# Hybrid linear-attention block with squared-ReLU MLP and gated per-layer embedding

A Trainium2 kernel in Tile, and a series of changes to it. Each change is traced through the code, then its result is given.

Each float32 operand of `project` and `product` is held as two F32R halves, a rounded high part and a remainder, and `product` issues three matmuls per 128-row step. The main loop walks `order`, 4 quarters by 8 output tiles, with weights staged in `wp` (3 `whl` slots, 2 `raw` slots); the MLP then runs Strassen products through `up` and `down`. Matmuls keep the written order under `tc.manual_schedule`, and `mm` calls `tick` every 8 matmuls, which resumes generators such as `normed`, `passed` and `up_operands` at the offsets given to `later`. Intermediate rows and quarters go through DRAM tiles of `dr`, while slot counts and tracked tile accesses order the other engines.

## The inputs

The reference program's inputs, by name, type and shape:

~~~text
x: float32 [1, 2048, 1024]
p: float32 [1, 1, 2048, 256]
pre_mix_norm: float32 [1, 1024]
w_in: float32 [1, 1024, 4104]
gdn_conv: float32 [1, 4, 1536]
gdn_a_log: float32 [1, 4]
gdn_dt_bias: float32 [1, 4]
gdn_norm: float32 [1, 128]
hgrn_lb_logits: float32 [1, 512]
hgrn_norm: float32 [1, 128]
w_out: float32 [1, 1024, 1024]
post_mix_norm: float32 [1, 1024]
pre_mlp_norm: float32 [1, 1024]
w_mlp_up: float32 [1, 1024, 4096]
w_mlp_down: float32 [1, 4096, 1024]
post_mlp_norm: float32 [1, 1024]
w_ple_proj: float32 [1, 256, 1024]
ple_norm: float32 [1, 1024]
w_ple_gate: float32 [1, 1024, 1024]
~~~

## The kernel

This version passes the check below. Parts that the changes do not touch are left out, as marked.

~~~python
from contextlib import ExitStack
from functools import partial
import numpy as np
import concourse.bass as bass
import concourse.tile as tile
from concourse import mybir
from concourse._compat import with_exitstack
F32 = mybir.dt.float32
F32R = mybir.dt.float32r
BF16 = mybir.dt.bfloat16
U32 = mybir.dt.uint32
AF = mybir.ActivationFunctionType
ALU = mybir.AluOpType
AX = mybir.AxisListType
PSUM = bass.MemoryType.PSUM
DRAM = bass.MemoryType.DRAM
P = 128
T = 2048
D = 1024
KD = D // P
QT = 512
NQ = T // QT
NC = QT // P
FF = 4096
PLE = 256
EPS = 1e-6
LEVELS = (1, 2, 4, 8, 16, 32, 64)
SB = 32
NB = P // SB
GR = P // (NC * NB)
GC = SB // GR
R_PREMIX, R_POSTMIX, R_PREMLP, R_POSTMLP, R_PLE = 0, 8, 16, 24, 32
R_GNORM, R_HNORM, R_LB, R_CONV = 40, 41, 42, 46
N_ROWS = R_CONV + 48
C_IDENT, C_NEG, C_UNIT, C_MASK = 0, 1, 3, 4
N_CONST = C_MASK + len(LEVELS)
OUT_STEPS = (1, 5) + tuple(range(7, 15)) + (15, 25)
MLP_STEPS = (1, 5) + tuple(range(7, 25, 2))
A_STEPS = ((3, 6, 7, 8, 9, 10, 12, 14) + tuple(range(16, 24)) + (24, 26, 28, 30, 32, 34, 36)
           + tuple(o for c in range(38, 50, 3) for o in (c, c + 1.5, c + 2))
           + (50, 52, 54, 56, 57, 58, 60, 61))
I_STEPS = (22,)
B_STEPS = (24, 26, 28, 30, 32, 34, 36, 38, 40, 42, 43, 44, 45, 46, 48, 50, 52, 53, 54, 56, 57)
A_AHEAD = (-8, -6)
A_LAST = (A_STEPS[:16] + (24, 25, 27, 28, 29, 30, 31) + tuple(range(32, 44))
          + (44, 46, 48, 49, 50, 51, 53, 54))
B_LAST = tuple(range(24, 38)) + (39, 41, 42, 43, 44, 46, 47)
LAST = 44
# ... lines 49 to 64 left out
def trunk(ctx, tc, x, xT, pT, vecs, w_in, w_ab, gdn_a_log, gdn_dt_bias, w_out, w_up, w_down,
          w_ple, w_gate, consts, out):
    nc = tc.nc
    V, S, G, PE = nc.vector, nc.scalar, nc.gpsimd, nc.tensor
    c0 = ctx.enter_context(tc.tile_pool(name="c0", bufs=1))
    ra = ctx.enter_context(tc.tile_pool(name="ra", bufs=10))
    wctx = ctx.enter_context(ExitStack())
    wp = wctx.enter_context(tc.tile_pool(name="wp", bufs=3, side="right"))
    st = ctx.enter_context(tc.tile_pool(name="st", bufs=2))
    cp = ctx.enter_context(tc.tile_pool(name="cp", bufs=1))
    ones = cp.tile([P, P], F32R, name="ones")
    sm = ctx.enter_context(tc.tile_pool(name="sm", bufs=3))
    sm.tile([P, 16], F32, tag="pad", name="pad", bufs=1)
    dr = ctx.enter_context(tc.tile_pool(name="dr", bufs=1, space=DRAM))
    pm = ctx.enter_context(tc.tile_pool(name="pm", bufs=2, space=PSUM))
    pp = ctx.enter_context(tc.tile_pool(name="pp", bufs=4, space=PSUM))
    ph = pp
    po = ctx.enter_context(tc.tile_pool(name="po", bufs=2, space=PSUM))
    def bank(name, pool=None):
        return (pool or pm).tile([P, QT], F32, tag="ps", name=name)
    def blk(c):
        return slice(c * P, (c + 1) * P)
    mixers = ctx.enter_context(ExitStack())
    cm = mixers.enter_context(tc.tile_pool(name="cm", bufs=1))
    cst = cm.tile([P, N_CONST, P], F32, name="cst")
    rows = cp.tile([N_ROWS, P], F32, name="rows")
    dec = c0.tile([4, 2], F32, name="dec")
# ... lines 92 to 95 left out
    cols = cp.tile([P, N_ROWS], F32, name="cols")
    ple_w = c0.tile([P, KD], F32, name="ple_w")
    def col(r):
        return cols[:, r : r + 1]
    lg = cols[:, R_LB : R_LB + 4]
    lb = c0.tile([P, 4], F32, name="lb")
    lb1 = c0.tile([P, 4], F32, name="lb1")
    ha = c0.tile([P, 4], F32, name="ha")
    hna = c0.tile([P, 4], F32, name="hna")
    hb = c0.tile([P, 4], F32, name="hb")
    nexpa = c0.tile([4, 1], F32, name="nexpa")
# ... lines 107 to 121 left out
    mhalf = c0.tile([P, NC], F32, name="mhalf")
    V.memset(mhalf, -0.5)
    one = cm.tile([P, P], F32, name="one")
    V.memset(one, 1.0)
    V.tensor_copy(ones, one)
    def rsqrt(v):
        G.tensor_tensor(v, v, mhalf, ALU.pow)
    def split(t, eng, raw):
        S.activation(t[:, 0], raw, AF.Copy)
        eng.tensor_tensor(t[:, 1], raw, t[:, 0], ALU.subtract)
    def weights(name, src, k=KD):
        w = wp.tile([P, 2, k, P], F32R, tag="whl", name=f"w_{name}")
        raw = wp.tile([P, k, P], F32, tag="raw", name=f"raw_{name}", bufs=2)
        nc.sync.dma_start(raw, src)
        split(w, G, raw)
        return w
    cached, sumd = {}, {}
    def keep(key, w):
        c = dr.tile([P, 2 * KD * P], F32, name=f"cache_{key}")
        nc.sync.dma_start(c, w.bitcast(F32).rearrange("p h k n -> p (h k n)"))
        cached[key] = c
    def reload(key, name):
        w = wp.tile([P, 2, KD, P], F32R, tag="whl", name=f"w_{name}")
        nc.sync.dma_start(w.bitcast(F32).rearrange("p h k n -> p (h k n)"), cached[key])
        return w
    def gemm(ps, terms):
        n = len(terms)
        for i, (a, b) in enumerate(terms):
            PE.matmul(ps, a, b, start=i == 0, stop=i == n - 1)
    def project(ps, w, xt):
        terms = []
        for k, xk in enumerate(xt):
            terms += [(w[:, 0, k, :], xk[:, 0, :]), (w[:, 0, k, :], xk[:, 1, :]), (w[:, 1, k, :], xk[:, 0, :])]
        gemm(ps, terms)
    def operand(pool, src, name, scale=None, rsb=None, raw=None, stage=None):
        if raw is None:
            raw = stage.tile([P, QT], F32, tag="ld", name=f"raw_{name}", bufs=2)
# ... lines 159 to 161 left out
        t = pool.tile([P, 2, QT], F32R, tag="ring", name=name)
        split(t, V, raw)
        return t
    def plain(t):
        return t[:, 1].bitcast(F32)
    def split_in_place(t):
        S.activation(t[:, 0], plain(t), AF.Copy)
        V.tensor_tensor(t[:, 1], plain(t), t[:, 0], ALU.subtract)
    def squares(acc, src, k, name, eng=V):
        if acc is None:
            acc = st.tile([P, QT], F32, tag="acc", name=f"acc_{name}", bufs=3)
            S.activation(acc, src, AF.Square)
        else:
            sq = st.tile([P, QT], F32, tag="sq", name=f"sq_{name}_{k}", bufs=1)
            S.activation(sq, src, AF.Square)
            eng.tensor_tensor(acc, acc, sq, ALU.add)
        return acc
    def spread(m, name):
        rd = dr.tile([1, QT], F32, name=f"rd_{name}")
        nc.sync.dma_start(rd.rearrange("o (p n) -> (o p) n", n=NC), m)
        return rd
    def spread_load(rd, name, pool=None, tag="rsb", bufs=2):
        rsb = (pool or st).tile([P, QT], F32, tag=tag, name=f"rsb_{name}", bufs=bufs)
        nc.sync.dma_start(rsb, rd.broadcast_to([P, QT]))
        return rsb
    def row_norm(acc, scale, eps, name):
        out = []
        for _ in norm_steps(acc, scale, eps, name, out.append):
            pass
        return out[0]
    def tok(q):
        return slice(q * QT, (q + 1) * QT)
    mixd = [[dr.tile([P, QT], F32, name=f"mixd{q}_{k}") for k in range(KD)] for q in range(NQ)]
    h1d = [[dr.tile([P, QT], F32, name=f"h1d{q}_{k}") for k in range(KD)] for q in range(NQ)]
    h2d = [[dr.tile([P, QT], F32, name=f"h2d{q}_{k}") for k in range(KD)] for q in range(NQ)]
    ed = [[dr.tile([P, QT], F32, name=f"ed{q}_{k}") for k in range(KD)] for q in range(NQ)]
    ple_r = [None] * NQ
    def norm_steps(acc, scale, eps, name, done, pool=None):
        hl = st.tile([P, 2, QT], F32R, tag="hl", name=f"hl_{name}", bufs=1)
# ... lines 201 to 207 left out
        sd = dr.tile([1, QT], F32, name=f"sd_{name}")
        nc.sync.dma_start(sd, row)
        yield
        m = sm.tile([P, NC], F32, tag="m", name=f"m_{name}")
# ... lines 212 to 216 left out
        rd = dr.tile([1, QT], F32, name=f"rd_{name}")
        nc.sync.dma_start(rd.rearrange("o (p n) -> (o p) n", n=NC), m)
        done(rd)
    def stage_ple(i, name):
        raw = wp.tile([P, KD, P], F32, tag="raw", name=f"raw_{name}", bufs=2)
        nc.sync.dma_start(raw.rearrange("p (d k) n -> p d k n", k=2),
                          w_ple[4 * i : 4 * i + 4].rearrange("d p k n -> p d k n"))
        def ready(eng):
            w = wp.tile([P, 2, KD, P], F32R, tag="whl", name=f"w_{name}")
            for half in range(2):
                sl = slice(half * KD // 2, (half + 1) * KD // 2)
                split(w[:, :, sl], eng, raw[:, sl])
            return w
        return ready
    def embed_tile(q, d, w, pt, accs, pool, bufs):
        ps = bank(f"mme_{q}_{d}")
        project(ps, w[:, :, 2 * (d % 4) : 2 * (d % 4) + 2], pt)
        e = pool.tile([P, QT], F32, tag="ld", name=f"e{q}_{d}", bufs=bufs)
        S.activation(e, ps, AF.Copy)
        accs[q] = squares(accs[q], ps, d, f"e{q}")
        return lambda: nc.sync.dma_start(ed[q][d], e)
    ctx.enter_context(tc.manual_schedule(engines={mybir.EngineType.PE}))
    x_r, xts, accs = {}, {0: []}, {0: None, 1: None}
    turn, second = [0], []
    def next_pool():
        turn[0] += 1
        return ra if (turn[0] - 1) % 28 < 10 else second[0]
    xin = {}
    def mix_operands(q):
        xin[q] = []
        for k in range(KD):
            t = next_pool().tile([P, 2, QT], F32R, tag="ring", name=f"mixT{q}_{k}")
            nc.sync.dma_start(plain(t), mixd[q][k])
            split_in_place(t)
            xin[q].append(t)
            yield
    order = [(q, d) for q in range(NQ) for d in range(KD)]
    staged_out, ready, RAW = {}, {}, 3
    def stage_out(j):
        if j < len(order) and order[j][0] < RAW:
            raw = wp.tile([P, KD, P], F32, tag="raw", name=f"raw_out{j}", bufs=2)
            nc.sync.dma_start(raw, w_out[order[j][1]])
            staged_out[j] = raw
    def ready_out(j):
        if j >= len(order):
            return
        if j not in staged_out:
            ready[j] = reload(f"out{order[j][1]}", f"out{j}")
            return
        ready[j] = wp.tile([P, 2, KD, P], F32R, tag="whl", name=f"w_out{j}")
        split(ready[j], V, staged_out.pop(j))
        if order[j][0] == 0:
            keep(f"out{order[j][1]}", ready[j])
    clock, agenda = [0], {}
    def tick():
        for gen in agenda.pop(clock[0], ()):
            next(gen, None)
        clock[0] += 1
    def half():
        for gen in agenda.pop(clock[0] - 0.5, ()):
            next(gen, None)
    with ExitStack() as ectx:
        es = ectx.enter_context(tc.tile_pool(name="es", bufs=1))
        with tc.manual_schedule(engines={mybir.EngineType.SP}):
            ple0 = stage_ple(0, "plea0")
            praw = [es.tile([P, 2, QT], F32, name=f"praw{q}") for q in range(2)]
            nc.sync.dma_start(praw[0], pT[:, tok(0)].rearrange("(k p) t -> p k t", p=P))
            rows4 = x[tok(0), :].rearrange("(p c) d -> p c d", c=NC)
            xs = es.tile([P, NC, D], F32, name="xs")
            for c in range(0, NC, 2):
# ... lines 287 to 290 left out
            nc.sync.dma_start(dec[:, 1:2], gdn_dt_bias.rearrange("o h -> h o"))
            nc.sync.dma_start(praw[1], pT[:, tok(1)].rearrange("(k p) t -> p k t", p=P))
            ple1 = stage_ple(1, "plea1")
            xraw = es.tile([P, KD, QT], F32, name="xraw")
# ... lines 295 to 300 left out
            ss = c0.tile([P, NC], F32, tag="ss", name="ss_x0", bufs=2)
# ... lines 302 to 322 left out
    with mixers as mctx:
        mp = mctx.enter_context(tc.tile_pool(name="mp", bufs=1))
        m2 = mctx.enter_context(tc.tile_pool(name="m2", bufs=2))
        def flat(t):
            return t.rearrange("p a b -> p (a b)")
        def mt(name, tag, bufs=1, shape=(P, NC, P)):
            return mp.tile(list(shape), F32, tag=tag, name=name, bufs=bufs)
        hist = mp.tile([P, 12, 3], F32, name="hist")
        bound = mp.tile([P, 12, 3], F32, name="bound")
        V.memset(bound, 0.0)
        um = {lev: mp.tile([P, NC // 2, P], F32, name=f"um{lev}") for lev in (5, 6)}
        part = {lev: mp.tile([P, NC // 2, P], F32, name=f"part{lev}") for lev in (5, 6)}
        xt_full = mp.tile([P, NC, P], F32, name="xt_full")
# ... lines 336 to 338 left out
        for h in range(8):
            s0 = mp.tile([P, P], F32, tag=f"S{h}", name=f"S{h}_0", bufs=2)
            V.memset(s0, 0.0)
            state[h] = s0
        def x_scale(q):
            ss2 = sm.tile([P, 2, NC], F32, tag="ss2", name=f"ss2_x{q}")
            rows4 = x[tok(q), :].rearrange("(p c) d -> p c d", c=NC)
            halves, loaded = [(c, a) for c in range(NC) for a in range(2)], []
            for i in range(len(halves) + 1):
                if i < len(halves):
                    c, a = halves[i]
                    t = m2.tile([P, QT], F32, tag="ld", name=f"xs{q}_{c}_{a}", bufs=2)
# ... lines 351 to 357 left out
            ss = c0.tile([P, NC], F32, tag="ss", name=f"ss_x{q}", bufs=2)
# ... lines 359 to 363 left out
        def stage(name, src, k=KD):
            raw = wp.tile([P, k, P], F32, tag="raw", name=f"raw_{name}", bufs=2)
            nc.sync.dma_start(raw, src)
            def ready():
                w = wp.tile([P, 2, k, P], F32R, tag="whl", name=f"w_{name}")
                split(w, V, raw)
                return w
            return ready
        def decays(ps, q):
            gb = mt(f"gb_{q}", "gb", 1, (36, QT))
            sp = m2.tile([4, QT], F32, tag="tmp", name=f"sp_{q}")
            se = m2.tile([4, QT], F32, tag="th", name=f"se_{q}")
# ... lines 376 to 386 left out
            gd = dr.tile([4, QT], F32, name=f"gd{q}")
# ... lines 388 to 397 left out
            gcol = sm.tile([P, NC, 36], F32, tag="gcol", name=f"gcol_{q}", bufs=2)
# ... lines 399 to 401 left out
        def boundary():
            w = cols[:, R_CONV : R_CONV + 36].rearrange("p (t j) -> p t j", t=3)
            V.tensor_tensor(bound, hist, w[:, 0, :, None].broadcast_to([P, 12, 3]), ALU.mult)
            for tap, n in ((1, 2), (2, 1)):
                t = sm.tile([P, 12, n], F32, tag="bt", name=f"bt{tap}", bufs=1)
                V.tensor_tensor(t, hist[:, :, tap:], w[:, tap, :, None].broadcast_to([P, 12, n]), ALU.mult)
                V.tensor_tensor(bound[:, :, :n], bound[:, :, :n], t, ALU.add)
        def conv_silu(ps, j, name, tag, bufs, back):
            acc = m2.tile([P, QT], F32, tag="tmp", name=f"acc_{name}")
# ... lines 411 to 416 left out
            y = m2.tile([P, QT], F32, tag=tag, name=f"y_{name}", bufs=bufs)
# ... lines 418 to 425 left out
        def by_pair(t):
            return t.rearrange("p (n two) i -> p n two i", two=2)
        def odd_back(t):
            return t.rearrange("p (n two b i) -> p n two b i", two=2, b=NB, i=SB)[:, :, 1, ::-1]
        def odd(t):
            return t.rearrange("p (n two b i) -> p n two b i", two=2, b=NB, i=SB)[:, :, 1]
        def even(t):
            return t.rearrange("p (n two i) -> p n two i", two=2, i=P)[:, :, 0]
        def turned(src, name, pool=None):
            ps = bank(f"t_{name}", pool)
            for c in range(NC):
                PE.transpose(ps[:, blk(c)], src[:, blk(c)], ident)
            return ps
        def gate(ps, name):
            zt = m2.tile([P, QT], F32, tag="zt", name=f"zt_{name}", bufs=4)
            S.activation(zt, ps, AF.Silu)
            return zt
        def finish(q, h, pso, zt, extra, eps, n):
            og = st.tile([P, QT], F32, tag="late", name=f"og_{n}")
            sq = st.tile([P, QT], F32, tag="acc", name=f"osq_{n}", bufs=3)
# ... lines 446 to 458 left out
        def rows_of(g):
            return slice(g * SB, (g + 1) * SB)
        def gdn_mixer(q, h, live):
# ... lines 462 to 468 left out
            cd = sm.tile([P, NC], F32, tag="cd", name=f"cd_{n}")
            tail = sm.tile([P, NC], F32, tag="tail", name=f"tail_{n}")
# ... lines 471 to 481 left out
            ssk = sm.tile([P, NC], F32, tag="ssk", name=f"ssk_{n}")
            rk = sm.tile([P, NC], F32, tag="rk", name=f"rk_{n}")
            cc = sm.tile([P, NC], F32, tag="cc", name=f"cc_{n}")
            ncc = sm.tile([P, NC], F32, tag="ncc", name=f"ncc_{n}")
            inv = sm.tile([P, NC], F32, tag="inv", name=f"inv_{n}")
            psk = turned(kT, f"k{n}", pp)
            ktail = mt(f"kt_{n}", "ktail", 2)
            for c in range(NC):
                junk = m2.tile([P, P], BF16, tag="jk", name=f"jk_{n}_{c}")
# ... lines 491 to 504 left out
            q2 = m2.tile([P, QT], F32, tag="q2", name=f"q2_{n}")
# ... lines 506 to 528 left out
            ud = dr.tile([NC, NB, SB, SB], F32, name=f"ud_{n}")
# ... lines 530 to 558 left out
            xd = dr.tile([NC, NB, SB, SB], F32, name=f"xd_{n}")
# ... lines 560 to 569 left out
            def pairs(out, lhsT, rhs):
                for p in range(2):
                    PE.matmul(out[:, p], lhsT[:, p], rhs[:, p], start=True, stop=True)
            def two(t):
                return t.rearrange("p (n two) i -> p n (two i)", two=2)
            def pair_bank(name):
                return bank(f"{name}_{n}", pp)[:, : QT // 2].rearrange("p (a i) -> p a i", a=2)
# ... lines 577 to 605 left out
            for c in range(NC):
# ... lines 607 to 609 left out
                r = m2.tile([P, P], F32, tag="r", name=f"r_{n}_{c}", bufs=1)
# ... lines 611 to 614 left out
                w = m2.tile([P, P], F32, tag="w", name=f"w_{n}_{c}")
# ... lines 616 to 619 left out
                s2 = mp.tile([P, P], F32, tag=f"S{h}", name=f"S_{n}_{c}", bufs=2)
# ... lines 621 to 625 left out
            yield from finish(q, h, pso, live.pop("z"), q2, EPS * EPS * P, n)
        def side(t, n, s, late):
            h = n // 2
            return bass.AP(t.tensor, t.offset + (s if late else 0),
                           [list(t.ap[0]), [h - s if late else h + s, 2], [2 * s, h // (2 * s)], [1, s]])
        def side_of_chunks(t, s, late):
            return bass.AP(t.tensor, t.offset + (s if late else 0),
                           [list(t.ap[0]), [QT // 2 - s if late else QT // 2 + s, 2], [P, 2], [2 * s, P // (2 * s)], [1, s]])
        def fold(dst, src, func, scale=1.0):
            for odd in range(2):
                t = src.rearrange("p (n two t) -> p n two t", two=2, t=P)[:, :, odd]
                S.activation(dst[:, odd * QT // 2 : (odd + 1) * QT // 2].rearrange("p (n t) -> p n t", t=P),
                             t[:, :, ::-1] if odd else t, func, scale=scale)
        def hgrn_mixer(q, h, live):
# ... lines 640 to 648 left out
            def by_half(t, s):
                return t.rearrange("p (a n s) -> p a n s", a=2, s=s)
# ... lines 651 to 659 left out
            for lev, s in enumerate(LEVELS):
# ... lines 661 to 686 left out
                if 2 * s < P:
                    keys = m2.tile([P, QT // 2], F32, tag="keys", name=f"keys_{n}_{lev}")
# ... lines 689 to 703 left out
            for c in range(NC):
# ... lines 705 to 709 left out
                s2 = mp.tile([P, P], F32, tag=f"S{4 + h}", name=f"S_{n}_{c}", bufs=2)
# ... lines 711 to 716 left out
        def to_k(ps, q, h, g, b):
            g["k"] = conv_silu(ps, 4 + h, f"kg{q}_{h}", "kT", 2, True)
        def to_q(ps, q, h, g, b):
            g["q"] = conv_silu(ps, h, f"qg{q}_{h}", "qT", 2, False)
        def to_v(ps, q, h, g, b):
            g["v"] = conv_silu(ps, 8 + h, f"vg{q}_{h}", "vT", 1, True)
        def to_z(ps, q, h, g, b):
            g["z"] = gate(ps, f"zg{q}_{h}")
        def to_f(ps, q, h, g, b):
            n = f"h{q}_{h}"
            th = m2.tile([P, QT], F32, tag="th", name=f"th_{n}")
            fold(th, ps, AF.Tanh, 0.5)
            f = m2.tile([P, QT], F32, tag="f", name=f"f_{n}", bufs=1)
            qk = m2.tile([P, 2, QT], F32, tag="qk", name=f"qk_{n}")
# ... lines 731 to 733 left out
        def to_i(ps, q, h, g, b):
            iT = m2.tile([P, QT], F32, tag="tmp", name=f"iT_h{q}_{h}")
            fold(iT, ps, AF.Copy)
            b["i"] = iT
        def turn_i(q, h, b):
            n = f"h{q}_{h}"
            v = m2.tile([P, NC, P], F32, tag="v", name=f"v_{n}", bufs=2)
# ... lines 741 to 743 left out
        def to_hq(ps, q, h, g, b):
            fold(b["qk"][:, 0], ps, AF.Silu)
        def to_hg(ps, q, h, g, b):
            b["z"] = gate(ps, f"gh{q}_{h}")
        KINDS = ((4, to_k), (0, to_q), (8, to_v), (12, to_z), (16, to_f), (20, to_i), (24, to_hq), (28, to_hg))
        decay = {}
        works = []
        def at(t, gen, offsets):
            for o in offsets:
                agenda.setdefault(t + o, []).append(gen)
        def call(t, fn):
            def once():
                fn()
                yield
            at(t, once(), (0,))
        STEPS = SPT = 3
# ... lines 760 to 774 left out
        def stage_work(j):
            if j < len(works) and works[j][3] == 0:
                staged[j] = stage(works[j][0], works[j][2])
        def split_work(j):
            if j < len(works):
                split_w[j] = staged.pop(j)() if j in staged else reload(works[j][1], works[j][0])
        def keep_work(j):
            if works[j][3] == 0:
                keep(works[j][1], split_w[j])
        def load_x(q):
            rsb = spread_load(x_r[q], f"x{q}", m2, "rsx", 1)
            raws = {}
            def load(k):
                raws[k] = m2.tile([P, QT], F32, tag="ld", name=f"raw_xt{q}_{k}", bufs=2)
                nc.sync.dma_start(raws[k], xT[blk(k), tok(q)])
            def scale(k):
                V.scalar_tensor_tensor(raws[k], raws[k], col(R_PREMIX + k), rsb, ALU.mult, ALU.mult)
            def ready(k):
                t = ra.tile([P, 2, QT], F32R, tag="ring", name=f"xt{q}_{k}")
                split(t, V, raws.pop(k))
                xts[q].append(t)
# ... lines 796 to 799 left out
            for k in (2, 4):
                t = wp.tile([P, 2, QT], F32, tag="raw", name=f"raw_xt{q}_{k}", bufs=2)
# ... lines 802 to 816 left out
        def down_sums(g):
            a = [wp.tile([P, 2, QT], F32, tag="raw", name=f"wd{g}_{i}", bufs=2) for i in range(2)]
# ... lines 819 to 828 left out
            for i, names in enumerate((("2", "3"), ("4", "1"))):
                c = dr.tile([P, 2 * QT], F32, name=f"sumd{g}_{i}")
# ... lines 831 to 912 left out
    second.append(ctx.enter_context(tc.tile_pool(name="rb", bufs=18, reuse_waits="tile")))
    f2 = ctx.enter_context(tc.tile_pool(name="f2", bufs=1, reuse_waits="tile"))
    octx = ctx.enter_context(ExitStack())
    tp = octx.enter_context(tc.tile_pool(name="tp", bufs=2, reuse_waits="tile"))
    beat = [0]
    def later(gen, offsets):
        for o in offsets:
            agenda.setdefault(clock[0] + o, []).append(gen)
    def mm(ps, a, b, start, stop):
        if beat[0] % 8 == 0:
            tick()
        beat[0] += 1
        PE.matmul(ps, a, b, start=start, stop=stop)
    def product(ps, w, xt, start=True, stop=True):
        terms = []
        for wk, xk in zip(w, xt):
            terms += [(wk[0], xk[:, 0, :]), (wk[0], xk[:, 1, :]), (wk[1], xk[:, 0, :])]
        n = len(terms)
        for i, (a, b) in enumerate(terms):
            mm(ps, a, b, start and i == 0, stop and i == n - 1)
    def columns(*tiles):
        return [(t[:, 0, k, :], t[:, 1, k, :]) for t in tiles for k in range(t.shape[2])]
    def ytile(name):
        return f2.tile([P, QT], F32, tag="y", name=name, bufs=16)
    def late(src, name):
        t = st.tile([P, QT], F32, tag="late", name=name)
        nc.sync.dma_start(t, src)
        return t
    h1_r = [None] * NQ
    def rstd_steps(acc, scale, eps, name, done, pool=None, home=None, wait=False):
        hl = st.tile([P, 2, QT], F32R, tag="hl", name=f"hl_{name}", bufs=1)
        split(hl, V, acc)
        yield
        ps = bank(f"nrm_{name}", pool or pp)
        PE.matmul(ps, ones, hl[:, 0, :], start=True, stop=False)
        PE.matmul(ps, ones, hl[:, 1, :], start=False, stop=True)
        r = home() if home else st.tile([P, QT], F32, tag="rsb", name=f"r_{name}", bufs=2)
        t = st.tile([P, QT], F32, tag="sq", name=f"rr_{name}", bufs=1)
        V.tensor_scalar(acc, ps, scale, eps, ALU.mult, ALU.add)
        S.activation(r, acc, AF.Ln)
        S.activation(r, r, AF.Exp, scale=-0.5)
        S.activation(t, r, AF.Square)
        V.tensor_tensor(t, t, acc, ALU.mult)
        V.tensor_scalar(t, t, -0.5, 1.5, ALU.mult, ALU.add)
        V.tensor_tensor(r, r, t, ALU.mult)
        if wait:
            yield
        done(r)
    def row_of(rows, q):
        def store(r):
            rows[q] = dr.tile([1, QT], F32, name=f"row{len(kept_rows)}")
            kept_rows.append(rows[q])
            nc.sync.dma_start(rows[q], r[0:1, :])
        return store
    kept_rows = []
    def residual(q, y_of, rsb, skip, gain, dst, name, sums=None):
        xk = late(skip(0), f"x{name}{q}_0")
        y = y_of(0)
        total, put = None, None
        for d in range(KD):
            yield
            if put:
                nc.sync.dma_start(*put)
            if d + 1 < KD:
                nxt, ynxt = late(skip(d + 1), f"x{name}{q}_{d + 1}"), y_of(d + 1)
            V.scalar_tensor_tensor(y, y, col(gain + d), rsb, ALU.mult, ALU.mult)
            V.tensor_tensor(y, y, xk, ALU.add)
            put = dst[d], y
            if sums is not None:
                total = squares(total, y, d, f"{sums}{q}")
            xk, y = nxt, ynxt
        yield
        nc.sync.dma_start(*put)
        return total
    def normed(q, ys, acc, skip, gain, dst, name, sums=None, pool=None):
        rd = []
        yield from rstd_steps(acc, 1.0 / D, EPS, f"{name}{q}", rd.append, pool)
        total = yield from residual(q, lambda d: ys[d], rd[0], skip, gain, dst, name, sums)
        if sums is not None:
            yield from rstd_steps(total, 1.0 / D, EPS, f"{sums}{q}", partial(h1_r.__setitem__, q), pool,
                                  lambda: tp.tile([P, QT], F32, tag="rsn", name=f"rn{q}"))
    o_r = {}
    def passed(q):
        rsb = spread_load(o_r[q], f"po{q}")
        def y_of(d):
            y = ytile(f"yp{q}_{d}")
            nc.sync.dma_start(y, yod[q][d])
            return y
        total = yield from residual(q, y_of, rsb, lambda d: xT[blk(d), tok(q)], R_POSTMIX, h1d[q], "p", "h")
        yield from rstd_steps(total, 1.0 / D, EPS, f"h{q}", row_of(h1_r, q), po, wait=True)
    yod = {q: [dr.tile([P, QT], F32, name=f"yod{q}_{d}") for d in range(KD)] for q in (2, 3)}
    def run(gen):
        for _ in gen:
            pass
    tops = {}
    def moving(half, n, k, raw):
        x = next_pool().tile([P, 2, QT], F32R, tag="ring", name=f"t{n}_{half}_{k}")
        split(x, V, raw)
        tops[half][n].append(x)
    def start_operands(half):
        tops[half] = {n: [] for n in ("11", "3", "1", "2", "21", "4", "22")}
    first_b = {}
    def early_operands():
        start_operands(0)
        for k in range(KD // 2):
            for n, kk in (("11", k), ("21", k + KD // 2)):
                b = first_b[kk] = ytile(f"be_{kk}")
                nc.sync.dma_start(b, h1d[0][kk])
                V.scalar_tensor_tensor(b, b, col(R_PREMLP + kk), h1_r[0], ALU.mult, ALU.mult)
                moving(0, n, k, b)
                yield
    def up_operands(half, rsb):
        qs = (2 * half, 2 * half + 1)
        early = half in tops
        if not early:
            start_operands(half)
        for k in range(KD // 2):
            n = f"{half}_{k}"
            b11, b21, b12, b22, t3, t2, t4 = (once(lambda i=i: ytile(f"b{i}_{n}")) for i in range(7))
            if early:
                b11, b21 = (lambda k=k: first_b[k]), (lambda k=k: first_b[k + KD // 2])
            for b, s, kk in ((b12, 1, k), (b22, 1, k + KD // 2), (b11, 0, k), (b21, 0, k + KD // 2)):
                if early and s == 0:
                    continue
                nc.sync.dma_start(b(), h1d[qs[s]][kk])
                V.scalar_tensor_tensor(b(), b(), col(R_PREMLP + kk), rsb[s], ALU.mult, ALU.mult)
            yield
            if not early:
                moving(half, "11", k, b11())
            V.tensor_tensor(t3(), b22(), b12(), ALU.subtract)
            V.tensor_tensor(b12(), b12(), b11(), ALU.subtract)
            yield
            moving(half, "3", k, t3())
            moving(half, "1", k, b12())
            yield
            V.tensor_tensor(t2(), b22(), b12(), ALU.subtract)
            moving(half, "2", k, t2())
            if not early:
                moving(half, "21", k, b21())
            yield
            V.tensor_tensor(t4(), b21(), t2(), ALU.subtract)
            moving(half, "4", k, t4())
            moving(half, "22", k, b22())
            yield
    def once(make):
        kept = []
        def get():
            if not kept:
                kept.append(make())
            return kept[0]
        return get
    prep, x = None, {}
    def u_block(n, t, raw):
        x[n] = t
        split(t.rearrange("p h k n -> p h (k n)"), V, raw)
    def two_blocks(*them):
        w = wp.tile([P, 2, KD, P], F32R, tag="whl", name=f"w_u{them[0][0]}")
        halves = [w[:, :, : KD // 2], w[:, :, KD // 2 :]]
        for t, it in zip(halves, them):
            if it:
                u_block(it[0], t, it[1])
        return halves[1]
    for j, (q, d) in enumerate(order):
        if d == 0:
            ys, acc = [], None
            if q < 2:
                later(mix_operands(q + 1), range(2, 18, 2))
            if q == 1:
                later(mix_operands(3), range(17, 25))
        ready_out(j + 2)
        stage_out(j + 3)
        if j == len(order) - 5:
            u_raw = [wp.tile([P, 2, QT], F32, tag="raw", name=f"u_raw{i}", bufs=2) for i in range(2)]
            a1, a2 = w_up[0], w_up[FF // P // 2]
            for t, i, src in ((u_raw[0], 0, a1[:, : KD // 2]), (u_raw[1], 1, a1[:, KD // 2 :]),
                              (u_raw[0], 1, a2[:, : KD // 2]), (u_raw[1], 0, a2[:, KD // 2 :])):
                nc.sync.dma_start(t[:, i].rearrange("p (k n) -> p k n", n=P), src)
        if j == len(order) - 2:
            two_blocks(("11", u_raw[0][:, 0]), ("12", u_raw[1][:, 1]))
        if j == len(order) - 1:
            (a11, a21), (s1, s4) = ((t[:, 0], t[:, 1]) for t in u_raw)
            b22 = two_blocks(("22", s1), None)
            V.tensor_tensor(s1, s1, a21, ALU.add)
            V.tensor_tensor(a21, a11, a21, ALU.subtract)
            u_block("3", b22, a21)
        if (q, d) == (2, 1):
            early = early_operands()
            later(early, range(KD))
        if prep is None and h1_r[1] is not None:
            run(early)
            prep = up_operands(0, h1_r)
            later(prep, range(0, 24, 1))
        if j in held:
            ps = held.pop(j)
        else:
            ps = bank(f"mmo_{q}_{d}", pp)
            product(ps, columns(ready.pop(j)), xin[q])
        y = ytile(f"yo{q}_{d}") if q < 2 else tp.tile([P, QT], F32, tag="stg", name=f"yo{q}_{d}")
        S.activation(y, ps, AF.Copy)
        acc = squares(acc, ps, d, f"o{q}")
        ys.append(y)
        if q >= 2:
            nc.sync.dma_start(yod[q][d], y)
        if d == KD - 1 and q < 2:
            later(normed(q, ys, acc, lambda d, q=q: xT[blk(d), tok(q)], R_POSTMIX, h1d[q], "o", "h"), OUT_STEPS)
        elif d == KD - 1:
            later(rstd_steps(acc, 1.0 / D, EPS, f"o{q}", row_of(o_r, q), po, wait=True), OUT_STEPS[:2] + (9,))
    b2 = two_blocks(("1", s1), None)
    V.tensor_tensor(a11, s1, a11, ALU.subtract)
    u_block("2", b2, a11)
    V.tensor_tensor(s4, s4, a11, ALU.subtract)
    u_block("4", wp.tile([P, 2, KD // 2, P], F32R, tag="raw", name="w_u4", bufs=2), s4)
    run(prep)
# ... lines 1126 to 1128 left out
    def block(name):
        return bp[0].tile([P, 2, KD // 2, P], F32R, tag="blk", name=name)
    NG = FF // P // 2
    def up_weights(half, g, x):
        n = f"{half}_{g}"
        kh = KD // 2
        a1, a2 = w_up[g], w_up[g + NG]
        a = {}
        for k, src in (("11", a1[:, :kh]), ("21", a2[:, :kh]), ("22", a2[:, kh:]), ("12", a1[:, kh:])):
            a[k] = ytile(f"a{k}_{n}")
            nc.sync.dma_start(a[k].rearrange("p (k n) -> p k n", n=P), src)
        yield
        def to(k, raw):
            x[k] = block(f"wu{k}_{n}")
            split(x[k].rearrange("p h k n -> p h (k n)"), V, raw)
        to("11", a["11"])
        s1 = ytile(f"s1_{n}")
        V.tensor_tensor(s1, a["21"], a["22"], ALU.add)
        V.tensor_tensor(a["21"], a["11"], a["21"], ALU.subtract)
        yield
        to("12", a["12"])
        s2 = ytile(f"s2_{n}")
        V.tensor_tensor(s2, s1, a["11"], ALU.subtract)
        yield
        to("2", s2)
        yield
        to("3", a["21"])
        yield
        to("22", a["22"])
        s4 = ytile(f"s4_{n}")
        V.tensor_tensor(s4, a["12"], s2, ALU.subtract)
        yield
        to("1", s1)
        to("4", s4)
    STRASSEN_DOWN = True
    hidd = {}
    def keep_hidden(half, g, n, t):
        hidd[half, n, g] = dr.tile([P, QT], F32, name=f"hid{n}_{half}_{g}")
        nc.sync.dma_start(hidd[half, n, g], t)
    def down_quadrant(i, j, g):
        return w_down[blk(g + NG * j), i * D // 2 : (i + 1) * D // 2]
    def hidden(half, g, c):
        n = f"{half}_{g}"
# ... lines 1172 to 1184 left out
    stored = []
    def up(half, g, x, between, together=False):
        n = f"{half}_{g}"
        t = tops[half]
        c = {}
        def add(new, old, ps):
            if old != new:
                c[new] = ytile(f"u{new}_{n}")
            V.tensor_tensor(c[new], c[old], ps, ALU.add)
        pools = (pp, pp, pm, po, pp, pp, pm, po)
        seven = (("11", "11"), ("12", "21"), ("2", "2"), ("3", "3"), ("22", "4"), ("1", "1"), ("4", "22"))
        for i, (w, m) in enumerate(seven):
            for gen in between.get(i, ()):
                next(gen, None)
            if i == 2 and stored:
                next(stored.pop(0), None)
            if i in (3, 6):
                k = "11" if i == 3 else "21"
                keep_hidden(half, g, k, c[k])
            if together and i == 2:
                rest = seven[2:]
                sums = [bank(f"u{w}_{n}", pool) for (w, m), pool in zip(rest, pools[2:])]
                for k in range(KD // 2):
                    for ps, (w, m) in zip(sums, rest):
                        product(ps, columns(x[w])[k : k + 1], t[m][k : k + 1], k == 0, k == KD // 2 - 1)
            if together and i >= 2:
                ps = sums[i - 2]
            else:
                ps = bank(f"u{w}_{n}", pools[i])
                product(ps, columns(x[w]), t[m])
            if i == 0:
                c["u"] = ytile(f"u_{n}")
                S.activation(c["u"], ps, AF.Copy)
            elif i == 1:
                add("11", "u", ps)
            elif i == 2:
                add("u", "u", ps)
            elif i == 3:
                add("22", "u", ps)
            elif i == 4:
                add("21", "22", ps)
            elif i == 5:
                add("22", "22", ps)
                add("u", "u", ps)
            else:
                add("u", "u", ps)
                c["12"] = c["u"]
            for k in {1: ("11",), 4: ("21",), 5: ("22",), 6: ("12",)}.get(i, ()):
                S.activation(c[k], c[k], AF.Relu)
                S.activation(c[k], c[k], AF.Square)
        gen = hidden(half, g, c)
        next(gen)
        stored.append(gen)
    if STRASSEN_DOWN:
        DOWN = (("11", "11"), ("12", "21"), ("2", "2"), ("3", "3"), ("22", "4"), ("1", "1"), ("4", "22"))
    else:
        DOWN = (("11", "11"), ("12", "21"), ("21", "11"), ("22", "21"), ("11", "12"), ("12", "22"), ("21", "12"),
                ("22", "22"))
    ND = len(DOWN) * NG
    LOOK = 3
    ring = {}
    def down_pair(half, j):
# ... lines 1247 to 1250 left out
        a = bp[0].tile([P, 2, QT], F32R, tag="blk", name=f"da_{half}_{j}")
# ... lines 1252 to 1258 left out
        b = bp[0].tile([P, 2, QT], F32R, tag="blk", name=f"db_{half}_{j}")
# ... lines 1260 to 1263 left out
    def down_pairs(half):
        for j in range(LOOK):
            down_pair(half, j)
            yield
    def down(half, between):
# ... lines 1269 to 1271 left out
        def close(s, tiles):
            for d, t in enumerate(tiles):
                acc[s] = squares(acc[s], t, f"{len(y)}_{d}", f"y{qs[s]}", G)
        def end(s, pool):
            ys = y["11"] + y["21"] if s == 0 else y["12"] + y["22"]
            later(normed(qs[s], ys, acc[s], lambda d, q=qs[s]: h1d[q][d], R_POSTMLP, h2d[qs[s]], "y", pool=pool),
                  MLP_STEPS)
        def copies(ps, n):
            y[n] = [ytile(f"y{n}_{half}_{d}") for d in range(4)]
            for t, b in zip(y[n], ps):
                S.activation(t, b, AF.Copy)
        def sums(ps, n, m):
            new = y[m] if n == m else [ytile(f"y{n}_{half}_{d}") for d in range(4)]
            for t, u, b in zip(new, y[m], ps):
                V.tensor_tensor(t, u, b, ALU.add)
            y[n] = new
# ... lines 1288 to 1334 left out
    def gate_operands(q):
        xin[q] = []
        for k in range(KD):
            t = next_pool().tile([P, 2, QT], F32R, tag="ring", name=f"h2T{q}_{k}")
            nc.sync.dma_start(plain(t), h2d[q][k])
            split_in_place(t)
            xin[q].append(t)
            yield
    gated = {}
    def gate_weights(half, d):
        if d >= KD:
            half, d = half + 1, d - KD
        if half > 1:
            return
        gated[half, d] = []
        for k in range(2):
            raw = ytile(f"rg_{half}_{d}_{k}")
            nc.sync.dma_start(raw.rearrange("p (k n) -> p k n", n=P), w_gate[d][:, k * KD // 2 : (k + 1) * KD // 2])
            t = block(f"wg_{half}_{d}_{k}")
            split(t.rearrange("p h k n -> p h (k n)"), V, raw)
            gated[half, d].append(t)
    def first_gates():
        for d in range(2):
            gate_weights(0, d)
            yield
    nxt = {}
    gen = up_weights(0, 1, nxt)
    next(gen)
    up(0, 0, x, {}, True)
    wctx.close()
    bp.append(ctx.enter_context(tc.tile_pool(name="bp", bufs=10, side="right", reuse_waits="tile")))
    run(gen)
    x = nxt
    for half in range(2):
        for g in range(NG):
            if half == 0 and g == 0:
                continue
            between = {}
            if g + 1 < NG:
                nxt = {}
                gen = up_weights(half, g + 1, nxt)
                between = {i: [gen] for i in range(7)}
            else:
                pairs = down_pairs(half)
                between = {i: [pairs] for i in (2, 4, 6)}
            if half == 0 and g == 1:
                later(passed(2), list(range(2, 38, 4)) + [40, 46, 50])
            if half == 0 and g == 6:
                later(passed(3), list(range(2, 38, 4)) + [40, 46, 50])
            up(half, g, x, between)
            x = nxt
        if half == 0:
            x, nxt = {}, {}
            gen = up_weights(1, 0, x)
            between = {i: [gen] for i in range(1, 8)}
            ops = up_operands(1, [spread_load(h1_r[q], f"n{q}") for q in (2, 3)])
            for i in range(ND - 4, ND - 67, -3):
                between.setdefault(i, []).append(ops)
        else:
            gen = first_gates()
            between = {i: [gen] for i in (3, 1)}
            ops = [gate_operands(0), gate_operands(1)]
            for n, o in enumerate(ops):
                for i in range(56 - 8 * n, 56 - 8 * n - 9, -1):
                    between.setdefault(i, []).append(o)
        down(half, between)
        for v in between.values():
            for gen in v:
                run(gen)
        assert not stored
    def embedded(q, d, rsb):
        t = bp[0].tile([P, 2, QT], F32, tag="blk", name=f"eg{q}_{d}")
        nc.sync.dma_start(t[:, 0], ed[q][d])
        V.scalar_tensor_tensor(t[:, 0], t[:, 0], ple_w[:, d : d + 1], rsb, ALU.mult, ALU.mult)
        return t
    rsb = {q: spread_load(ple_r[q], f"pg{q}", None, "acc", 3) for q in (0, 1)}
# ... lines 1411 to 1448 left out
def tiles(w):
    k, n = w.shape
    return w.reshape(k // P, P, n // P, P).transpose(2, 1, 0, 3)
def kernel(x, p, pre_mix_norm, w_in, gdn_conv, gdn_a_log, gdn_dt_bias, gdn_norm, hgrn_lb_logits,
# ... lines 1453 to 1473 left out
    for name, v in given:
        v = np.ascontiguousarray(v)
        arrays[f"in_{name}_dram"] = v
        args.append(nc.dram_tensor(f"in_{name}_dram", v.shape, mybir.dt.from_np(v.dtype),
                                   kind="ExternalInput").ap())
    args.append(nc.dram_tensor("out_0_dram", (D, T), F32, kind="ExternalOutput").ap())
# ... lines 1480 to 1484 left out
~~~

## The check

Each version is built for the chip and then run in the instruction-level simulator with its race detector on. The run must end, and the outputs must be finite and agree with the reference within bounds. A version can fail by a data race (a PSUM bank conflict among them), a semaphore race, a deadlock, NaN or inf, wrong values, a read of memory that it has not written, or a refusal by the build. The simulator fills memory that was never written with NaN and refuses most reads of bytes that still belong to an earlier tile. Tile gives a tile its slot at its first write; tiles of one tag take their slots in the order in which the code first writes them, while other ready work may be reordered; a deadlock over slots is found when the kernel is built.

## Change 1, to the kernel above

~~~diff
--- before.py
+++ after.py
@@ -251,9 +251,9 @@
             xin[q].append(t)
             yield
     order = [(q, d) for q in range(NQ) for d in range(KD)]
-    staged_out, ready, RAW = {}, {}, 3
+    staged_out, ready, rests, RAW, RESTS = {}, {}, {}, 3, 5
     def stage_out(j):
-        if j < len(order) and order[j][0] < RAW:
+        if j < len(order) and (order[j][0] < RAW or order[j][1] < RESTS):
             raw = wp.tile([P, KD, P], F32, tag="raw", name=f"raw_out{j}", bufs=2)
             nc.sync.dma_start(raw, w_out[order[j][1]])
             staged_out[j] = raw
@@ -1000,6 +1000,15 @@
             return y
         total = yield from residual(q, y_of, rsb, lambda d: xT[blk(d), tok(q)], R_POSTMIX, h1d[q], "p", "h")
         yield from rstd_steps(total, 1.0 / D, EPS, f"h{q}", row_of(h1_r, q), po, wait=True)
+    def summed(q):
+        total, y = None, late(yod[q][0], f"ys{q}_0")
+        for d in range(KD):
+            yield
+            nxt = late(yod[q][d + 1], f"ys{q}_{d + 1}") if d + 1 < KD else None
+            total = squares(total, y, d, f"o{q}")
+            y = nxt
+        yield
+        yield from rstd_steps(total, 1.0 / D, EPS, f"o{q}", row_of(o_r, q), po, wait=True)
     yod = {q: [dr.tile([P, QT], F32, name=f"yod{q}_{d}") for d in range(KD)] for q in (2, 3)}
     def run(gen):
         for _ in gen:
@@ -1377,10 +1386,10 @@
             else:
                 pairs = down_pairs(half)
                 between = {i: [pairs] for i in (2, 4, 6)}
-            if half == 0 and g == 1:
-                later(passed(2), list(range(2, 38, 4)) + [40, 46, 50])
-            if half == 0 and g == 6:
-                later(passed(3), list(range(2, 38, 4)) + [40, 46, 50])
+            if half == 0 and g in (2, 6):
+                later(summed((g + 2) // 4 + 1), list(range(2, 20, 2)) + [20, 24, 28])
+            if half == 0 and g in (5, 9):
+                later(passed((g + 3) // 4), list(range(2, 38, 4)) + [40, 46, 50])
             up(half, g, x, between)
             x = nxt
         if half == 0:
~~~

The change loads and splits raw w_out weights for five more tiles of the last quarter, adds summed, which recomputes o_r from yod, and starts passed later. Two things are to be checked: whether the late, acc and hl slots can be granted in order while summed(3) and passed(2) interleave, and whether h1_r[2] and h1_r[3] are set before spread_load reads them for up_operands(1).

Each `up` call sends 84 matmuls through `mm`, a tick per 8. Counted from the launch of `passed(2)` at g 5, it resumes at 2, 6, ..., 34, 40, 46, 50; `summed(3)`, launched 10 ticks later, resumes at 12, 14, ..., 30, 34, 38. A resume requests one `late` tile, then reads its previous one without needing the new one, so each generator keeps one live and `bufs=2` suffices. They hold one `acc` each out of 3. `hl` is split at 30 and multiplied at 34 by `summed(3)`, then at 40 and 46 by `passed(2)`; the single slot follows the matmul order.

`summed` needs 12 resumes and has 12 offsets, storing `o_r[q]` at 28. `passed(q)` starts three `up` calls later, 252 matmuls or at least 31 ticks. It also takes 12 resumes and stores `h1_r[q]` at 50. From g 9 to the loop's end run 588 matmuls, at least 73 ticks, and only then does `spread_load(h1_r[q], f"n{q}")` execute, so both rows exist.

The last raw tile staged, for j 28, is split at j 26; `u_raw` comes at j 27.

Verdict: it passes the check.

Result: the version passed the check.

## Change 2, on top of change 1

~~~diff
--- before.py
+++ after.py
@@ -1106,7 +1106,7 @@
             u_block("3", b22, a21)
         if (q, d) == (2, 1):
             early = early_operands()
-            later(early, range(KD))
+            later(early, range(11, 11 + KD))
         if prep is None and h1_r[1] is not None:
             run(early)
             prep = up_operands(0, h1_r)
@@ -1118,14 +1118,13 @@
             product(ps, columns(ready.pop(j)), xin[q])
         y = ytile(f"yo{q}_{d}") if q < 2 else tp.tile([P, QT], F32, tag="stg", name=f"yo{q}_{d}")
         S.activation(y, ps, AF.Copy)
-        acc = squares(acc, ps, d, f"o{q}")
+        if q < 2:
+            acc = squares(acc, ps, d, f"o{q}")
+        else:
+            nc.sync.dma_start(yod[q][d], y)
         ys.append(y)
-        if q >= 2:
-            nc.sync.dma_start(yod[q][d], y)
         if d == KD - 1 and q < 2:
             later(normed(q, ys, acc, lambda d, q=q: xT[blk(d), tok(q)], R_POSTMIX, h1d[q], "o", "h"), OUT_STEPS)
-        elif d == KD - 1:
-            later(rstd_steps(acc, 1.0 / D, EPS, f"o{q}", row_of(o_r, q), po, wait=True), OUT_STEPS[:2] + (9,))
     b2 = two_blocks(("1", s1), None)
     V.tensor_tensor(a11, s1, a11, ALU.subtract)
     u_block("2", b2, a11)
@@ -1138,7 +1137,7 @@
     def block(name):
         return bp[0].tile([P, 2, KD // 2, P], F32R, tag="blk", name=name)
     NG = FF // P // 2
-    def up_weights(half, g, x):
+    def up_weights(half, g, x, ahead=False):
         n = f"{half}_{g}"
         kh = KD // 2
         a1, a2 = w_up[g], w_up[g + NG]
@@ -1150,6 +1149,17 @@
         def to(k, raw):
             x[k] = block(f"wu{k}_{n}")
             split(x[k].rearrange("p h k n -> p h (k n)"), V, raw)
+        if ahead:
+            s1, s2, s4 = (ytile(f"s{i}_{n}") for i in (1, 2, 4))
+            V.tensor_tensor(s1, a["21"], a["22"], ALU.add)
+            V.tensor_tensor(a["21"], a["11"], a["21"], ALU.subtract)
+            V.tensor_tensor(s2, s1, a["11"], ALU.subtract)
+            V.tensor_tensor(s4, a["12"], s2, ALU.subtract)
+            yield
+            for k, t in (("11", a["11"]), ("12", a["12"]), ("2", s2), ("3", a["21"]), ("22", a["22"]), ("1", s1),
+                         ("4", s4)):
+                to(k, t)
+            return
         to("11", a["11"])
         s1 = ytile(f"s1_{n}")
         V.tensor_tensor(s1, a["21"], a["22"], ALU.add)
@@ -1367,9 +1377,9 @@
             gate_weights(0, d)
             yield
     nxt = {}
-    gen = up_weights(0, 1, nxt)
+    gen = up_weights(0, 1, nxt, True)
     next(gen)
-    up(0, 0, x, {}, True)
+    up(0, 0, x, {2: [gen]}, True)
     wctx.close()
     bp.append(ctx.enter_context(tc.tile_pool(name="bp", bufs=10, side="right", reuse_waits="tile")))
     run(gen)
~~~

The change leaves the sums of the last two quarters to summed, delays early_operands, and lets up_weights form its combinations before it writes blocks. Two things are to be checked: whether summed(q) sets o_r[q] before passed(q) reads it, and whether the y tiles held by up_weights leave slots for up(0, 0), with no block requested before bp opens.

`o_r[q]` is now stored only by `summed(q)`, which reads the `yod[q][d]` tiles that the main loop still writes. Its 12 resumes match its 12 offsets, the last at 28. `summed` starts at g 2 and 6, `passed` at g 5 and 9. The three `up` calls between send 252 matmuls, at least 31 ticks, and `passed` first resumes 2 ticks after that. So `o_r[q]` is set when `spread_load(o_r[q], f"po{q}")` runs.

The first `next(gen)` takes 4 y tiles for the raw blocks. At i 2 of `up(0, 0)` the second takes `s1`, `s2`, `s4` and stops at the `yield` before any `to`. `up` itself takes `u`, `u11`, `u22` and `u21`: 11 of the 16 slots. Earlier y tiles still held belong to `prep`, finished by `run(prep)`, and their splits need no new y tile. All seven sums can thus leave PSUM, and the matmuls finish with `wp`.

`run(gen)` follows `wctx.close()` and the opening of `bp`; its 7 blocks fit in 10 slots and free the seven y tiles.

Verdict: it passes the check.

Result: the version passed the check.

## Change 3, on top of change 2

~~~diff
--- before.py
+++ after.py
@@ -34,7 +34,7 @@
 N_ROWS = R_CONV + 48
 C_IDENT, C_NEG, C_UNIT, C_MASK = 0, 1, 3, 4
 N_CONST = C_MASK + len(LEVELS)
-OUT_STEPS = (1, 5) + tuple(range(7, 15)) + (15, 25)
+OUT_STEPS = ((1, 5) + tuple(range(7, 23, 2)) + (23, 33), (1, 5) + tuple(range(7, 15)) + (15, 25))
 MLP_STEPS = (1, 5) + tuple(range(7, 25, 2))
 A_STEPS = ((3, 6, 7, 8, 9, 10, 12, 14) + tuple(range(16, 24)) + (24, 26, 28, 30, 32, 34, 36)
            + tuple(o for c in range(38, 50, 3) for o in (c, c + 1.5, c + 2))
@@ -251,7 +251,7 @@
             xin[q].append(t)
             yield
     order = [(q, d) for q in range(NQ) for d in range(KD)]
-    staged_out, ready, rests, RAW, RESTS = {}, {}, {}, 3, 5
+    staged_out, ready, rests, RAW, RESTS = {}, {}, {}, 3, 6
     def stage_out(j):
         if j < len(order) and (order[j][0] < RAW or order[j][1] < RESTS):
             raw = wp.tile([P, KD, P], F32, tag="raw", name=f"raw_out{j}", bufs=2)
@@ -260,13 +260,22 @@
     def ready_out(j):
         if j >= len(order):
             return
+        q, d = order[j]
         if j not in staged_out:
-            ready[j] = reload(f"out{order[j][1]}", f"out{j}")
+            ready[j] = reload(f"out{d}", f"out{j}")
             return
-        ready[j] = wp.tile([P, 2, KD, P], F32R, tag="whl", name=f"w_out{j}")
-        split(ready[j], V, staged_out.pop(j))
-        if order[j][0] == 0:
-            keep(f"out{order[j][1]}", ready[j])
+        w = ready[j] = wp.tile([P, 2, KD, P], F32R, tag="whl", name=f"w_out{j}")
+        raw = staged_out.pop(j)
+        if q < RAW:
+            split(w, V, raw)
+        else:
+            nc.sync.dma_start(w[:, 1].bitcast(F32), rests[d])
+            S.activation(w[:, 0], raw, AF.Copy)
+        if q == 0 and d < RESTS:
+            rests[d] = dr.tile([P, KD, P], F32, name=f"rest{d}")
+            nc.sync.dma_start(rests[d], w[:, 1].bitcast(F32))
+        elif q == 0:
+            keep(f"out{d}", w)
     clock, agenda = [0], {}
     def tick():
         for gen in agenda.pop(clock[0], ()):
@@ -965,7 +974,7 @@
             nc.sync.dma_start(rows[q], r[0:1, :])
         return store
     kept_rows = []
-    def residual(q, y_of, rsb, skip, gain, dst, name, sums=None):
+    def residual(q, y_of, rsb, skip, gain, dst, name, sums=None, late=late):
         xk = late(skip(0), f"x{name}{q}_0")
         y = y_of(0)
         total, put = None, None
@@ -984,10 +993,10 @@
         yield
         nc.sync.dma_start(*put)
         return total
-    def normed(q, ys, acc, skip, gain, dst, name, sums=None, pool=None):
+    def normed(q, ys, acc, skip, gain, dst, name, sums=None, pool=None, late=late):
         rd = []
         yield from rstd_steps(acc, 1.0 / D, EPS, f"{name}{q}", rd.append, pool)
-        total = yield from residual(q, lambda d: ys[d], rd[0], skip, gain, dst, name, sums)
+        total = yield from residual(q, lambda d: ys[d], rd[0], skip, gain, dst, name, sums, late)
         if sums is not None:
             yield from rstd_steps(total, 1.0 / D, EPS, f"{sums}{q}", partial(h1_r.__setitem__, q), pool,
                                   lambda: tp.tile([P, QT], F32, tag="rsn", name=f"rn{q}"))
@@ -1020,6 +1029,14 @@
         tops[half][n].append(x)
     def start_operands(half):
         tops[half] = {n: [] for n in ("11", "3", "1", "2", "21", "4", "22")}
+    x_ahead = []
+    def load_skip():
+        for d in range(KD):
+            x_ahead.append(ytile(f"xa_{d}"))
+            nc.sync.dma_start(x_ahead[d], xT[blk(d), tok(1)])
+            yield
+    def ready_x(src, name):
+        return x_ahead.pop(0)
     first_b = {}
     def early_operands():
         start_operands(0)
@@ -1104,6 +1121,8 @@
             V.tensor_tensor(s1, s1, a21, ALU.add)
             V.tensor_tensor(a21, a11, a21, ALU.subtract)
             u_block("3", b22, a21)
+        if (q, d) == (2, 0):
+            later(load_skip(), (0, 0, 1, 1, 2, 2, 3, 3))
         if (q, d) == (2, 1):
             early = early_operands()
             later(early, range(11, 11 + KD))
@@ -1124,7 +1143,8 @@
             nc.sync.dma_start(yod[q][d], y)
         ys.append(y)
         if d == KD - 1 and q < 2:
-            later(normed(q, ys, acc, lambda d, q=q: xT[blk(d), tok(q)], R_POSTMIX, h1d[q], "o", "h"), OUT_STEPS)
+            later(normed(q, ys, acc, lambda d, q=q: xT[blk(d), tok(q)], R_POSTMIX, h1d[q], "o", "h",
+                         late=ready_x if q else late), OUT_STEPS[q])
     b2 = two_blocks(("1", s1), None)
     V.tensor_tensor(a11, s1, a11, ALU.subtract)
     u_block("2", b2, a11)
@@ -1396,10 +1416,11 @@
             else:
                 pairs = down_pairs(half)
                 between = {i: [pairs] for i in (2, 4, 6)}
-            if half == 0 and g in (2, 6):
-                later(summed((g + 2) // 4 + 1), list(range(2, 20, 2)) + [20, 24, 28])
-            if half == 0 and g in (5, 9):
-                later(passed((g + 3) // 4), list(range(2, 38, 4)) + [40, 46, 50])
+            if half == 0 and g in (1, 8):
+                later(summed(2 + g // 8), list(range(2, 20, 2)) + [20, 29, 31])
+            if half == 0 and g in (4, 11):
+                later(passed(2 + g // 11), list(range(2, 38, 4)) + [40, 46, 50] if g == 4 else
+                      list(range(2, 29, 3)) + [31, 39, 43])
             up(half, g, x, between)
             x = nxt
         if half == 0:
~~~

The change spaces out normed(0), preloads the skip input of normed(1) into y tiles, caches low halves of w_out in rests, and moves summed and passed. Two things are to be checked: whether x_ahead is filled, within the y slots, before ready_x pops it, and whether the single hl slot passes between normed(0) and normed(1) in the order of their PE matmuls.

`load_skip` is queued at j 16 for ticks 0, 0, 1, 1, 2, 2, 3, 3 and makes 8 y tiles. `normed(1)`, launched after j 15 at the same clock, first pops in its second resume at offset 5 and pops 8 times in all. The y slots hold 8 `yo1` tiles plus these 8, exactly 16, because `normed(0)` issues its last `put` at offset 23, one tick earlier. This place holds.

Count from the launch of `normed(0)` after j 7. Its eleventh resume, offset 23, splits into its second `hl` tile, and its twelfth, offset 33, issues the matmuls that read it. Eight products of 24 matmuls give 24 ticks, so `normed(1)` requests `hl` at 25 and issues its matmuls at 29.

`hl` has `bufs=1`. The tile of `normed(1)` waits for the matmuls at 33. PE is manually scheduled, and the Trainium skill's TensorE page says matmuls start and complete in program order, so those stand behind the matmuls at 29. Those need the tile that is waiting. The circle is closed, and no matmul after tick 29 can issue.

Verdict: it deadlocks.

Result: the version deadlocked.

~~~text
DeadlockException: Deadlock detected!
Tile hl_o1_13052 (needed by I-13053, InstActivation from kernel.py::130) is waiting for a slot of tag 'hl' of pool 'st' (bufs=1); all of that tag's slots are held by hl_h0_13010.
Tile w_out20_13131 (needed by I-13132, InstActivation from kernel.py::130) is waiting for a slot of tag 'whl' of pool 'wp' (bufs=3); all of that tag's slots are held by w_out17_12973, w_out18_13030, w_out19_13082.
Tile raw_out22_13177 (needed by I-13178, InstDMACopy from kernel.py::258) is waiting for a slot of tag 'raw' of pool 'wp' (bufs=2); all of that tag's slots are held by raw_out20_13085, raw_out21_13134.
[cut]
~~~
